# A change to a kernel

A Trainium2 kernel in raw Bass. Each change is traced through the code before it is run; then its result is given, and at the end why.

## The inputs

From the reference program:

~~~python
D_MODEL = 1024
BATCH = 1
SEQ = 256
DEPTH = 1
CHUNK = 64
D_PLE = 256
D_FF = 2816
D_CONV = 512
CONV_WIDTH = 31
N_HEADS_GLA = 4
D_GLA_K = 256
D_GLA_V = 512
HEAD_K = D_GLA_K // N_HEADS_GLA
HEAD_V = D_GLA_V // N_HEADS_GLA
GATE_RANK = 16
GATE_TAU = 16.0
D_MIX = D_CONV + D_GLA_V
D_IN = 2 * D_CONV + 2 * D_GLA_K + 2 * D_GLA_V + GATE_RANK
EPS = 1e-6
SPLIT_POINTS = (
    D_CONV,
    2 * D_CONV,
    2 * D_CONV + D_GLA_K,
    2 * D_CONV + 2 * D_GLA_K,
    2 * D_CONV + 2 * D_GLA_K + D_GLA_V,
    2 * D_CONV + 2 * D_GLA_K + 2 * D_GLA_V,
)
DEPTH_2 = 2
N_MIXERS = 2
N_A_LAYERS = (DEPTH_2 + 1) // 2
N_B_LAYERS = DEPTH_2 // 2
DA_HEADS = 8
DA_HEAD_DIM = 64
DA_V_DIM = 2 * DA_HEAD_DIM
Q_BLOCK = 128
REL_BUCKETS = 32
REL_MAX_EXACT = REL_BUCKETS // 2
REL_MAX_DIST = 128
SGU_CHUNK = 128
SGU_WIDTH = D_MODEL
SGU_GROUPS = 8
SGU_GROUP_DIM = SGU_WIDTH // SGU_GROUPS
N_MOD = 9
NEG_INF = -1e30
_drawn_inputs = setup_inputs
def setup_inputs(seed=0):
    out = dict(first_inputs(seed))
    for name, value in second_inputs(seed + 1).items():
        if name != "x":
            out[name + "_2"] = value
    return out
def setup_inputs(seed=0):
    import zlib
    import numpy as np
    out = dict(_drawn_inputs(seed))
    spreads = {}
    factors = {'conv_b': 3.447,
     'conv_ln_g': 2.671,
     'conv_ln_b': 7.12,
     'gate_b': 4.303,
     'gla_norm': 3.338,
     'ffn2_norm': 3.454,
     'ple_norm': 7.244,
     'ln_ffn1_2': 2.74,
     'ln_ffn2_2': 2.715,
     'attn_q_norm_2': 4.396,
     'attn_k_norm_2': 4.265,
     'attn_lq1_2': 64.0,
     'attn_lk1_2': 4.642,
     'attn_lq2_2': 48.104,
     'attn_subln_2': 12.989,
     'sgu_ln_g_2': 3.65,
     'sgu_ln_b_2': 25.606,
     'sgu_b_s_2': 2.712,
     'attn_lk2_2': 8.0}
    for name, (base, spread) in spreads.items():
        noise = np.random.default_rng([zlib.crc32(name.encode()), seed]).standard_normal(out[name].shape)
        drawn = base * np.exp(spread * noise) if base else spread * noise
        out[name] = __import__('jax').numpy.asarray(drawn.astype(out[name].dtype))
    for name, factor in factors.items():
        out[name] = (out[name] * factor).astype(out[name].dtype)
    return out
~~~

## The kernel

This version passes the check below. Parts that the changes do not touch are left out, as marked.

~~~python
from contextlib import ExitStack
import numpy as np
import concourse.bass as bass
from concourse import mybir
ALU = mybir.AluOpType
ACT = mybir.ActivationFunctionType
F32 = mybir.dt.float32
F32R = mybir.dt.float32r
I32 = mybir.dt.int32
AX_X = mybir.AxisListType.X
P = 128
T = 256
D = 1024
KT = D // P
F = 2816
NC = 256
STEPS = F // NC
# ... lines 18 to 20 left out
CONV = 31
# ... lines 22 to 24 left out
HA = 8
HEAD_SCALE = CHUNK ** -0.5
FILL = 2
LN_EXP = "natural_log_exp_and_others"
NB = 32
# ... lines 30 to 38 stand in the diff
assert sum(ROWS) == F // P and CH == 2 * D
STAGES = [("ffn", FFN_CHUNKS), ("mix", 14), ("ffn", FFN_CHUNKS), ("ple", 5), ("renorm", 0),
          ("ffn", FFN_CHUNKS), ("attn", 16), ("ffn", FFN_CHUNKS), ("renorm", 0),
          ("ffn", FFN_CHUNKS), ("sgu", 12), ("ffn", FFN_CHUNKS), ("renorm", 0)]
BASE = [sum(c for _, c in STAGES[:n]) for n in range(len(STAGES))]
TOTAL = sum(c for _, c in STAGES)
DEFER = (2, 7, 9, 11)
DEF_NO = [sum(m in DEFER for m in range(n)) for n in range(len(STAGES))]
# ... lines 47 to 51 left out
JOINT = [n > 0 and STAGES[n - 1][0] == "renorm" for n in range(len(STAGES))]
# ... lines 53 to 55 left out
AFTER_NO = [sum(AFTER_FFN[:n]) for n in range(len(STAGES))]
UP_NO = [sum(STEPS - (m in DEFER) for m in range(n) if STAGES[m][0] == "ffn") for n in range(len(STAGES))]
GATE_NO = [(STEPS - 1) * f for f in FFN_NO]
def rows_of(a):
    return KT if a < GATED else ROWS[(a - GATED) % 3]
def width(c):
    for n, (kind, count) in enumerate(STAGES):
# ... lines 63 to 80 stand in the diff
NCOLS = _at
X_PARTS = 4
SKEW = 384
def two_blocks(nc, a, out):
    with ExitStack() as ctx:
        def sb(name, shape, dt=F32):
            return ctx.enter_context(nc.sbuf_tensor(name, shape, dt))
        def sem(name):
            return ctx.enter_context(nc.semaphore(name))
# ... lines 90 to 93 left out
        xs = sb("xs", [P, 2, KT, T + 2], F32R)
        xs_hi, xs_lo = xs[:, 0, :, 0:T], xs[:, 1, :, 0:T]
# ... lines 96 to 103 stand in the diff
        cols = sb("cols_sb", [P, NCOLS])
        consts = sb("consts_sb", [P, 6, P])
        tri, low_mask, up_mask, ident, causal, pair_ones = (consts[:, i, :] for i in range(6))
        ones_d = sb("ones_d", [P, P])
        ones_c = sb("ones_c", [P, P])
        ones_v = sb("ones_v", [P, P])
        ones_1 = sb("ones_1", [P, P])
# ... lines 111 to 117 stand in the diff
        joint_g = sb("joint_g", [P, 2 * KT])
        joint_a = sb("joint_a", [P, 2 * KT])
# ... lines 120 to 150 left out
        q_s, k_s, log_a, e_pos, e_neg, k_exp = (carve(2 * T) for _ in range(6))
# ... lines 152 to 155 left out
        ln_mean_s, ln_rstd_s = carve(T), carve(T)
# ... lines 157 to 163 stand in the diff
        bias_t = carve(HA * SKEW).rearrange("p (h j) -> p h j", h=HA)
        top[0] = 0
        q_raw, k_raw, qk_sq, q_n, k_n = (carve(2 * T) for _ in range(5))
        va = carve(2 * T).rearrange("p (a n) -> p a n", a=2)
        logit = [carve(2 * SKEW).rearrange("p (c j) -> p c j", c=2) for _ in range(2)]
# ... lines 169 to 186 left out
        banks8 = ctx.enter_context(nc.psum_tensor("banks8", [P, 8, 2 * T], F32))
        bank = [banks8[:, i, :] for i in (0, 1, 2, 3, 4, 6, 5, 7)]
        GATE_UP_AT, DOWN_AT = (4, 6, 2), (6, 0, 4, 2)
# ... lines 190 to 194 left out
        raw_in = [sem(f"raw_in{i}") for i in range(SLOTS)]
        first_in = [sem(f"first_in{g}") for g in range(3)] + [raw_in[0]]
        first_hi, first_lo = sem("first_hi"), sem("first_lo")
        hi_ready, lo_ready, chunks_done = (sem(s) for s in ("hi_ready", "lo_ready", "chunks_done"))
        x_in = [sem(f"x_in{i}") for i in range(X_PARTS)]
        x_ready, sq_ready, ss_ready = sem("x_ready"), sem("sq_ready"), sem("ss_ready")
        log_ready, rstd_ready, t_ready = sem("log_ready"), sem("rstd_ready"), sem("t_ready")
        xhi_ready, xs_ready, sq_added = sem("xhi_ready"), sem("xs_ready"), sem("sq_added")
# ... lines 203 to 212 stand in the diff
        memsets, dve_chain = sem("memsets"), sem("dve_chain")
        out_done = sem("out_done")
        S = {}
        def ev(name):
            if name not in S:
                S[name] = sem(name)
            return S[name]
# ... lines 220 to 223 left out
        def modc(layer, m, k, n=1):
            return mod[:, layer, 8 * m + k:8 * m + k + n]
        def norm_cols(n):
# ... lines 227 to 231 left out
            layer, j = (0, n - 5) if n < 8 else (1, n - 9)
# ... lines 233 to 247 left out
        def sides(a):
            at = GATE_UP_AT[a % 3]
            return banks8[:, at:at + 2, 0:T], banks8[:, at:at + 2, T:2 * T]
        def two(t):
            return t[:, :].rearrange("p (a n) -> p a n", a=2)
# ... lines 253 to 261 stand in the diff
        OUT_BANK = [2, 4, 5, 0]
        @block.sync
        def _(sp):
            def load(c, src):
# ... lines 266 to 271 left out
                if c >= SLOTS:
                    sp.wait_ge(lo_ready, c - SLOTS + 1)
                sp.dma_start(raw[:, s, 0:width(c)].rearrange("p (k n) -> p k n", k=src.shape[1]), src)\
                    .then_inc(raw_in[s], 16)
            def over_k(w, at):
# ... lines 277 to 290 stand in the diff
                    w_in, w_down = a[f"ffn{f + 1}_w_in"][0], a[f"ffn{f + 1}_w_out"][0]
                    return w_in[:, 0:F], w_in[:, F:2 * F], w_down
                layer, j = (f - 2) // 2, f % 2 + 1
                return tuple(a[f"ffn{j}_{w}_2"][layer] for w in ("wg", "wu", "wd"))
            def ffn(n):
                gate, up, down = ffn_weights(n)
                f, c0 = FFN_NO[n], BASE[n]
                for i in range(FFN_CHUNKS):
                    if i < GATED:
                        load(c0 + i, over_k((gate, up)[i % 2], i // 2 * NC))
                    else:
                        pair, part = divmod(i - GATED, 3)
                        k0 = sum(ROWS[:part]) * P
                        w = down[k0:k0 + ROWS[part] * P, pair * NC:(pair + 1) * NC]
                        load(c0 + i, w.rearrange("(k p) n -> p k n", p=P))
# ... lines 306 to 320 stand in the diff
            sp.dma_start(cols[:, :], a["cols"]).then_inc(cols_in, 16)
            for n, (kind, _) in enumerate(STAGES):
# ... lines 323 to 325 left out
                elif kind == "mix":
                    for j, at in enumerate(MIX_COLS):
# ... lines 328 to 349 left out
            for k in range(0, KT, KT // X_PARTS):
                sp.wait_ge(x_ready, 8 * (len(STAGES) - 1) + k + KT // X_PARTS)
                sp.dma_start(out[:, k:k + KT // X_PARTS, :], x[:, k:k + KT // X_PARTS, :]).then_inc(out_done, 16)
            sp.wait_ge(out_done, 16 * X_PARTS)
        @block.gpsimd
        def _(pool):
            pool.memset(eps_col[:, :], EPS).then_inc(memsets, 1)
            pool.memset(one_col[:, :], 1.0).then_inc(memsets, 1)
            pool.memset(ones_d[:, :], 1.0 / D).then_inc(memsets, 1)
# ... lines 359 to 361 left out
            pool.memset(zero_col[:, :], 0.0).then_inc(memsets, 1)
# ... lines 363 to 384 left out
            pool.wait_ge(x_ready, 8 * 2)
# ... lines 386 to 389 left out
            for lo, n, at in ((SKEW - T, T, 0), (0, P, P)):
                src = bass.AP(skewed.tensor, P - 1 + at, [[SKEW - 1, P], [P * SKEW, HA], [1, n]])
# ... lines 392 to 400 left out
        def _(act):
# ... lines 402 to 424 left out
            def u_high(n, d, k):
                scale, shift = norm_cols(d)
# ... lines 427 to 439 left out
            def norm(n):
# ... lines 441 to 443 left out
                if not JOINT[n]:
# ... lines 445 to 474 left out
                    act.activation(rstd[:, 0:T], rstd[:, 0:T], ACT.Exp, scale=-0.5).then_inc(rstd_ready, 1)
# ... lines 476 to 478 left out
                for k in range(KT):
# ... lines 480 to 488 left out
                    if shift is None:
                        act.activation(xs_hi[:, k, :], xn[:, k, :], ACT.Copy).then_inc(xhi_ready, 1)
                    else:
                        act.activation(xs_hi[:, k, :], xn[:, k, :], ACT.Identity, bias=shift(k)).then_inc(xhi_ready, 1)
                if JOINT[n]:
                    act.wait_ge(ss_ready, n + 1)
                    total = bank[1][:, 0:T]
                    act.activation(rstd[:, T:2 * T], total, ACT.Ln, bias=eps_col[:, :]).then_inc(log_ready, 1)
                    act.wait_ge(log_ready, n + 1)
                    act.activation(rstd[:, T:2 * T], rstd[:, T:2 * T], ACT.Exp, scale=-0.5).then_inc(rstd_ready, 1)
            def ffn(n):
                f, c0 = FFN_NO[n], BASE[n]
                s0 = STEPS * f
# ... lines 502 to 504 left out
                def gate_low(s):
                    act.wait_ge(chunks_done, c0 + 2 * s + 1)
                    act.wait_ge(gu_ready, s0 + s)
                    act.activation(two(silu_g), sides(2 * s)[1], ACT.Copy).then_inc(gate_copied, 1)
                def silu_of_sum(s):
                    act.wait_ge(gate_summed, GATE_NO[n] + s)
                    act.activation(silu_g[:, :], silu_g[:, :], ACT.Silu).then_inc(silu_done, 1)
                def up_low(s):
                    act.wait_ge(chunks_done, c0 + 2 * s + 2)
                    if s0 + s:
                        act.wait_ge(gulo_ready, s0 + s)
                    act.activation(two(gu), sides(2 * s + 1)[1], ACT.Copy).then_inc(up_copied, 1)
# ... lines 517 to 543 stand in the diff
                        half = silu_g[:, j * T:(j + 1) * T]
                        bias = zero_col[:, :] if norm_cols(n)[1] is None else u_bias[:, 0, j, :]
                        ins = act.activation(half, half, ACT.Silu, bias=bias)
                    ins.then_inc(silu_done, 1)
                else:
                    split(c0 + 2)
# ... lines 550 to 556 stand in the diff
                        act.activation(lam_e[:, :], bank[1][:, SKEW:SKEW + 2], ACT.Exp).then_inc(ev("lam_exp"), 1)
                        at = COLS["final_norm"][0]
                        act.activation(joint_g[:, :], cols[:, at:at + 2 * KT], ACT.Square).then_inc(ev("joint_sq"), 1)
                        act.wait_ge(ev("joint_sq"), 1)
                        act.activation(joint_g[:, :], joint_g[:, :], ACT.Sqrt, bias=eps_col[:, :])\
# ... lines 562 to 564 left out
                for a in range(2, GATED + 1):
                    if a % 2:
                        gate_low(a // 2)
                    elif a > 2 or not d:
                        up_low(a // 2 - 1)
                    split(c0 + a + 2)
                    if a % 2:
# ... lines 572 to 578 stand in the diff
                    if a == GATED + 1 and f == 1:
                        act.wait_ge(ev("p_in"), 16)
# ... lines 581 to 587 stand in the diff
                split(c + 3)
                for pair, s in ((0, c + 4), (1, c + 6)):
                    act.wait_ge(chunks_done, c + 2 * pair + 1)
                    if pair:
                        act.wait_ge(ev("glu_done"), 1)
                    act.activation(silu_g[:, :], bank[1 + 2 * pair][:, :], ACT.Sigmoid).then_inc(ev("conv_sig"), 1)
# ... lines 594 to 598 left out
                act.activation(q_s, bank[4][:, :], ACT.Copy, scale=HEAD_SCALE).then_inc(ev("qk_copied"), 1)
                split(c + 7)
                act.wait_ge(chunks_done, c + 6)
                act.activation(k_s, bank[5][:, :], ACT.Copy).then_inc(ev("qk_copied"), 1)
                act.wait_ge(ev("glr_done"), 1)
                act.wait_ge(ev("glr_ones"), 1)
                act.activation(glr[0:16, :], bank[MISC][0:16, 0:T], ACT.Copy).then_inc(ev("glr_copied"), 1)
# ... lines 606 to 613 left out
                act.activation(e_neg, e_pos, ACT.Exp, scale=-1.0).then_inc(ev("la_act"), 1)
                act.wait_ge(ev("la_act"), 2)
                act.activation(e_pos, e_neg, ACT.Ln, bias=one_col[:, :]).then_inc(ev("la_act"), 1)
# ... lines 617 to 622 left out
                act.activation(e_neg, bank[MISC][:, :], ACT.Exp, scale=-1.0).then_inc(ev("e_done"), 1)
                split(c + 10)
                act.wait_ge(ev("cum_end"), 1)
                for i in range(8):
                    act.activation(k_exp[:, i * CHUNK:(i + 1) * CHUNK], bank[MISC][:, i * CHUNK:(i + 1) * CHUNK],
                                   ACT.Exp, scale=-1.0, bias=cum_end[:, i:i + 1]).then_inc(ev("k_exp"), 1)
                act.activation(decay, cum_end, ACT.Exp).then_inc(ev("decay"), 1)
                for m in range(2):
                    act.wait_ge(chunks_done, c + 9 + m)
                    act.activation(silu_r[:, 2 * m:2 * m + 2, :], bank[2 + m][:, :].rearrange("p (a n) -> p a n", a=2),
                                   ACT.Silu).then_inc(ev("silu_r"), 1)
# ... lines 634 to 642 left out
                for par, r in enumerate(o_rstd):
                    act.wait_ge(ev("o_ms"), par + 1)
                    act.activation(r, bank[4 + par][:, :], ACT.Ln, bias=eps_col[:, :]).then_inc(ev("o_log"), 1)
                    act.wait_ge(ev("o_log"), par + 1)
                    act.activation(r, r, ACT.Exp, scale=-0.5).then_inc(ev("o_rstd"), 1)
                for h in range(HG):
                    act.wait_ge(cs_t, h + 1)
                    act.activation(cs_hi[:, 4 + h, :], xn[:, 4 + h, :], ACT.Copy).then_inc(cs_hi_ready, 1)
# ... lines 651 to 656 left out
                for k in range(CT):
                    act.wait_ge(ev("ln_t"), k + 1)
                    act.activation(xn[:, k, :], conv_y[:, k, :], ACT.Silu, scale=col("conv_ln_g", k),
                                   bias=col("conv_ln_b", k)).then_inc(ev("ln_silu"), 1)
# ... lines 661 to 680 left out
            def attention(n):
                c = BASE[n]
                def heads(i, j):
                    e = 2 * i + j
                    for m in range(4):
                        comp, part = m % 2, m // 2
                        act.wait_ge(ev("peak"), 2 * e + part + 1)
                        seg = logit[j][:, comp, (P if part else 0):(SKEW if part else P)]
                        act.activation(seg, seg, ACT.Exp, bias=peak[j][:, m:m + 1],
                                       accum_out=total[j][:, m:m + 1]).then_inc(ev("exp"), 1)
                def turned(i, j):
                    act.wait_ge(ev("turned"), 2 * i + j + 1)
                    act.activation(attn_t, bank[MISC][:, 0:SKEW], ACT.Copy).then_inc(ev("turned_copied"), 1)
# ... lines 694 to 780 left out
            def gating(n):
# ... lines 782 to 790 left out
                for j in range(4):
# ... lines 792 to 794 left out
                    if j == 0:
                        for t in range(2):
                            act.wait_ge(ev("v_centred"), 2)
                            act.activation(xn[:, 0:4, :] if t == 0 else xn[:, 4:8, :],
                                           v_g[:, t, :].rearrange("p (a n) -> p a n", a=4), ACT.Square,
                                           accum_out=v_var[:, t:t + 1]).then_inc(ev("v_sq"), 1)
                        act.wait_ge(ev("v_sq"), 2)
                        act.activation(v_rt, v_var, ACT.Sqrt, scale=1.0 / D, bias=eps_col[:, :]).then_inc(ev("v_rt"), 1)
# ... lines 803 to 805 left out
                for k in range(KT):
                    act.wait_ge(cs_t, 12 + k + 1)
                    act.activation(cs_hi[:, k, :], xn[:, k, :], ACT.Copy).then_inc(cs_hi_ready, 1)
# ... lines 809 to 817 left out
        def _(dve):
# ... lines 819 to 839 left out
            def u_low(m, k):
                scale, shift = norm_cols(m)
# ... lines 842 to 854 left out
            def renormed(n, root):
                scale, _ = norm_cols(n)
                for k in range(KT):
                    dve.scalar_tensor_tensor(out=x[:, k, :], in0=x[:, k, :], scalar=scale(k), in1=root,
                                             op0=ALU.mult, op1=ALU.mult).then_inc(x_ready, 1)
            def norm(n):
                scale, shift = norm_cols(n)
                if n == 0:
                    dve.wait_ge(cols_in, 16)
                    first_low(0)
# ... lines 865 to 870 stand in the diff
                if STAGES[n][0] == "renorm":
# ... lines 872 to 889 left out
            def ffn(n):
                f, c0 = FFN_NO[n], BASE[n]
                s0 = STEPS * f
                d = n in DEFER
                def gate_sum(s):
                    dve.wait_ge(gate_copied, GATE_NO[n] + s)
                    dve.tensor_tensor(two(silu_g), sides(2 * s)[0], two(silu_g), ALU.add).then_inc(gate_summed, 1)
                def gu_mul(s):
                    done = UP_NO[n] + s + 1 - d
                    dve.wait_ge(up_copied, done)
                    dve.tensor_tensor(two(gu), sides(2 * s + 1)[0], two(gu), ALU.add).then_inc(up_summed, 1)
                    dve.wait_ge(up_summed, done)
                    dve.wait_ge(silu_done, s0 + s + 1)
                    dve.tensor_tensor(gu[:, :], gu[:, :], silu_g[:, :], ALU.mult).then_inc(gu_ready, 1)
# ... lines 904 to 923 stand in the diff
                        (lambda k: half_g[:, layer, 8 * (j // 2) + k:8 * (j // 2) + k + 1])
                    layer, j = (0, n - 5) if n < 8 else (1, n - 9)
                    for side in range(2):
                        for k in ks:
                            if side:
                                dve.wait_ge(side_added, KT * f + k + 1)
                            elif k == KT - 1:
                                dve.wait_ge(chunks_done, c0 + FFN_CHUNKS)
                            elif k == KT - 2:
                                dve.wait_ge(tile_done, f + 1)
                            else:
                                dve.wait_ge(chunks_done, c0 + GATED + 3 * (k // 2) + 3)
                            src = banks8[:, DOWN_AT[k // 2] + k % 2, side * T:(side + 1) * T]
                            dve.scalar_tensor_tensor(out=x[:, k, :], in0=src, scalar=factor(k), in1=x[:, k, :],
                                                     op0=ALU.mult, op1=ALU.add)\
                                .then_inc(x_ready if side else side_added, 1)
# ... lines 940 to 942 left out
                def early(pair):
# ... lines 944 to 947 left out
                    if plain:
                        dve.wait_ge(ev("plain_sq"), 8 * (nxt // 8) + 2 * pair + 2)
# ... lines 950 to 962 left out
                if d:
                    dve.wait_ge(gulo_ready, s0)
                    u_scale(n, 1, gu)
                    split(c0 + 3)
                    dve.wait_ge(silu_done, s0 + 1)
                    dve.wait_ge(u_scaled, 2 * DEF_NO[n] + 2)
                    for j in range(2):
                        half = slice(j * T, (j + 1) * T)
                        bias = zero_col[:, :] if norm_cols(n)[1] is None else u_bias[:, 1, j, :]
# ... lines 972 to 974 left out
                else:
# ... lines 976 to 979 left out
                    if JOINT[n]:
                        dve.wait_ge(t_ready, 8 * SPLIT_NO[n] + 8)
                        dve.wait_ge(rstd_ready, n + 1)
                        renormed(n - 1, rstd[:, T:2 * T])
# ... lines 984 to 996 stand in the diff
                        split(c0 + a + 2)
                        ada_part(steps)
                        gu_low(a // 2 - 1)
                    elif a <= GATED:
                        gate_sum(a // 2)
                        split(c0 + a + 2)
                        ada_part(steps)
                    else:
                        pair, part = divmod(a - GATED, 3)
# ... lines 1006 to 1038 left out
                link(dve.tensor_scalar(sub_g[:, :], col("attn_subln_2"), 1.0 - LAMBDA_INIT, None, ALU.mult))
# ... lines 1040 to 1044 left out
            def residual(n, done, banks=range(4), ks=range(KT), adds=True):
                kind = STAGES[n][0]
                layer, j = (0, n - 5) if n < 8 else (1, n - 9)
                for k in ks:
                    if k % 2 == 0:
                        dve.wait_ge(*done(k // 2))
                    src = bank[banks[k // 2]][:, (k % 2) * T:(k % 2 + 1) * T]
# ... lines 1052 to 1057 left out
                    dve.scalar_tensor_tensor(out=x[:, k, :], in0=src, scalar=factor, in1=x[:, k, :],
                                             op0=ALU.mult, op1=ALU.add).then_inc(x_ready, 1)
                    if adds and k % 2 == 0 and k > 1:
                        add_squares(n + 1, k // 2 - 1)
            def projected(n, c):
                done = lambda b: (chunks_done, c + b + 1)
# ... lines 1064 to 1072 left out
                residual(n, done, ks=range(6, KT), adds=False)
                u_low(d, 6)
                u_low(d, 7)
# ... lines 1076 to 1082 stand in the diff
                    at = COLS[g][0] + 8 * layer
                    link(dve.scalar_tensor_tensor(out=a_col[:, layer, 8 * j:8 * j + 8],
                                                  in0=modc(layer, 3 * j + 1, 0, 8), scalar=one_col[:, :],
                                                  in1=cols[:, at:at + 8], op0=ALU.add, op1=ALU.mult))
                if part == 0:
                    at = COLS["final_norm"][0] + 8 * layer
                    link(dve.tensor_tensor(joint_a[:, 8 * layer:8 * layer + 8], a_col[:, layer, 0:8], cols[:, at:at + 8],
                                           ALU.mult))
                link(dve.tensor_scalar(half_g[:, layer, 8 * part:8 * part + 8], modc(layer, 6 * part + 2, 0, 8),
                                       0.5, None, ALU.mult))
            conv_step = [0]
            def conv(count):
                for _ in range(count):
# ... lines 1096 to 1098 left out
                    pair, j, k = i // (2 * CONV), (i % (2 * CONV)) // 2, i % 2
                    k += 2 * pair
                    src = glu[:, k, j:j + T]
                    w = col("conv_w", k * CONV + j)
                    if j == 0:
                        dve.wait_ge(ev("glu_done"), pair + 1)
# ... lines 1105 to 1111 left out
            def mix(n):
# ... lines 1113 to 1115 left out
                def gated(pair):
                    dve.wait_ge(ev("glu_pad"), 1)
                    dve.wait_ge(ev("conv_sig"), pair + 1)
                    dve.wait_ge(chunks_done, c + 2 * pair + 2)
# ... lines 1120 to 1222 left out
            def attention(n):
                c = BASE[n]
                def scored(i, j):
# ... lines 1226 to 1228 left out
                    for comp in range(2):
                        dve.wait_ge(ev("logits"), e + 1)
                        src = bank[(0 if e == 7 else 4) + comp]
# ... lines 1232 to 1368 left out
        def _(pe):
# ... lines 1370 to 1456 left out
            def norm(n, after=False, within=False):
# ... lines 1458 to 1466 left out
                if AFTER_FFN[n] and d is None:
                    pe.wait_ge(x_ready, 8 * (n - 1) + 4)
                def plain(ks):
                    for k in ks:
# ... lines 1471 to 1473 left out
                            pe.wait_ge(ev("plain_sq"), 8 * (n // 8) + k + 1)
# ... lines 1475 to 1483 stand in the diff
                        pe.wait_ge(sq_added, 3 * PAIRED_NO[n] + k // 2 + 1)
# ... lines 1485 to 1487 left out
                                    skip_group_check=True)
# ... lines 1489 to 1495 stand in the diff
            def ffn(n):
                f, c0 = FFN_NO[n], BASE[n]
# ... lines 1498 to 1521 stand in the diff
                    wide_u(slot(0), GATE_UP_AT[0], n, True).then_inc(chunks_done, 1)
                    norm(n - JOINT[n], within=True)
# ... lines 1524 to 1527 left out
                else:
# ... lines 1529 to 1531 left out
                    if n == 0:
# ... lines 1533 to 1535 left out
                                  skip_group_check=True).then_inc(ev("lam_sum"), 1)
                        pe.wait_ge(ev("table_in"), 32)
# ... lines 1538 to 1544 stand in the diff
                    elif a >= 3:
                        pe.wait_ge(silu_done, s0 + a // 2)
                    wide_joined(slot(a), GATE_UP_AT[a % 3], n, False)
                if JOINT[n]:
                    pe.wait_ge(log_ready, n + 1)
# ... lines 1550 to 1558 stand in the diff
                    order = [(r, nb) for nb in range(2) for r in range(rows)] if last else \
                        [(r, nb) for r in range(rows) for nb in range(2)]
                    for r, nb in order:
                        k = k0 + r
                        if pair == 0 and nb == 0 and (k % 2 == 0):
                            pe.wait_ge(gulo_ready, s0 + k // 2 + 1)
                        ins = joined(banks8[:, DOWN_AT[pair] + nb, :], slot(a), r, nb, g_pair[:, :, k, :], k == 0,
# ... lines 1566 to 1700 left out
            def attention(n):
# ... lines 1702 to 1717 left out
                def turn(i, j):
                    e = 2 * i + j
                    pe.wait_ge(ev("attn"), 2 * e + 2)
                    if e:
                        pe.wait_ge(ev("turned_copied"), e)
                    if j == 0 and i in (1, 2):
                        pe.wait_ge(ev("sub_kept"), i)
                    for m in range(3):
                        ins = pe.matmul(bank[MISC][:, m * P:(m + 1) * P], attn[:, m * P:(m + 1) * P], ident,
                                        is_transpose=True, start=(m == 0), stop=True, skip_group_check=True)
                    ins.then_inc(ev("turned"), 1)
# ... lines 1729 to 1904 left out
def kernel(**inputs):
    import concourse.bacc as bacc
    from concourse.bass_utils import run_bass_kernel_spmd
    a = {k: np.asarray(v) for k, v in inputs.items()}
    def tiles(v):
# ... lines 1910 to 1915 stand in the diff
    consts, one_hot = shape_constants()
    arrays = {
        "x": a["x"][0].reshape(T, KT, P).transpose(2, 1, 0),
        "p": a["p"][0, 0].reshape(T, 2, P).transpose(2, 1, 0),
        "cols": np.concatenate([tiles(parts[k]) for k in COLS], 1),
        "lam": np.stack([a[k][0] for k in ("attn_lq1_2", "attn_lk1_2", "attn_lq2_2", "attn_lk2_2")], 1),
# ... lines 1922 to 1938 left out
~~~

## The check

Each version is built for the chip and then run in the instruction-level simulator with its race detector on. The run must end, and the outputs must be finite and agree with the reference within bounds. A version can fail by a data race, a semaphore race, a deadlock, NaN or inf, wrong values, a read of memory that it has not written, or a refusal by the build. The simulator fills memory that was never written with NaN and refuses most reads of bytes that still belong to an earlier tile.

## Change 1, to the kernel above

~~~diff
--- before.py
+++ after.py
@@ -30,9 +30,11 @@
 LAMBDA_INIT = 0.2
 FLT_MAX = float(np.finfo(np.float32).max)
 TINY = 1e-36
-ADA_W = 512
-ADA_FFN = 9 * D // ADA_W // 2
-ADA_PER = KT - 1
+QUADS = 4
+ADA_W = 9 * D // 2 // QUADS
+ADA_T = D // (P // QUADS)
+ADA_RING = 3
+ADA_TILES = ADA_W // P
 GATED = 2 * STEPS
 ROWS = (6, 8, 8)
 FFN_CHUNKS = GATED + 4 * len(ROWS)
@@ -63,18 +65,17 @@
         if kind == "ffn" and BASE[n] <= c < BASE[n] + count:
             return rows_of(c - BASE[n]) * NC
     return CH
-ADA_STEPS = {a: 3 if a % 2 else 2 if a in (8, 14, 20) else 1 for a in range(3, GATED)}
-ADA_STEPS.update({23: 4, 24: 3, 26: 4, 27: 3, 29: 4, 30: 3})
-_slots = [a for a in sorted(ADA_STEPS) for _ in range(ADA_STEPS[a])]
-assert len(_slots) == ADA_PER * ADA_FFN
-ADA_FROM, ADA_HALF, ADA_TO = ([_slots[ADA_PER * b + k] for b in range(ADA_FFN)] for k in (0, 2, ADA_PER - 1))
-ADA_BLOCKS = 2 * ADA_FFN
+ADA_STEPS = {a: 1 for a in range(3, GATED)}
+ADA_STEPS.update({23: 2, 24: 2, 26: 2, 27: 2, 29: 2, 30: 2, 32: 1})
+ADA_SLOT = [a for a in sorted(ADA_STEPS) for _ in range(ADA_STEPS[a])]
+assert len(ADA_SLOT) == ADA_T
+MOD_AT = {1: 0, 5: 1, 6: 2, 10: 3}
 COLS = {}
 _at = 0
 for _name, _n in [("ffn1_norm", 8), ("mix_norm", 8), ("ffn2_norm", 8), ("ple_norm", 8), ("final_norm", 8),
                   ("ln_out_2", 16), ("ln_ffn1_2", 16), ("ln_mix_2", 16), ("ln_ffn2_2", 16),
                   ("conv_b", 4), ("conv_ln_g", 4), ("conv_ln_b", 4), ("gla_norm", 4), ("conv_w", 4 * CONV),
-                  ("attn_q_norm_2", 1), ("attn_k_norm_2", 1), ("attn_subln_2", 1), ("c_2", 8),
+                  ("attn_q_norm_2", 1), ("attn_k_norm_2", 1), ("attn_subln_2", 1), ("c_2", ADA_T),
                   ("ada_b_2", 144)]:
     COLS[_name] = (_at, _n)
     _at += _n
@@ -96,8 +97,8 @@
         u_bias = sb("u_bias", [P, 2, 2, 1])
         xn = sb("xn", [P, KT, T])
         ub = sb("ub", [P, KT, T])
-        ada = sb("ada", [P, 2, 4 * ADA_W])
-        ada_acc = [sb(f"ada_acc{i}", [P, ADA_W]) for i in range(2)]
+        ada_flat = sb("ada", [P, 4 * D])
+        ada_acc = sb("ada_acc", [P, ADA_W])
         silu_g = sb("silu_g", [P, 2 * T])
         gu = sb("gu", [P, 2 * T])
         rstd = sb("rstd", [P, 2 * T])
@@ -111,7 +112,7 @@
         eps_col = sb("eps_col", [P, 1])
         one_col = sb("one_col", [P, 1])
         zero_col = sb("zero_col", [P, 1])
-        c_act = sb("c_act", [P, KT])
+        c_act = sb("c_act", [P, ADA_T])
         mod = sb("mod", [P, 2, 72])
         a_col = sb("a_col", [P, 2, 3 * KT])
         half_g = sb("half_g", [P, 2, 2 * KT])
@@ -157,7 +158,6 @@
         cum_end = carve(8)
         decay = carve(8)
         assert top[0] <= KEPT
-        ada_flat = ada[:, :, :].rearrange("p a n -> p (a n)")
         q_dec, k_neg, q_neg, k_pos, k_end = (ada_flat[:, i * 2 * T:(i + 1) * 2 * T] for i in range(5))
         silu_r = ada_flat[:, 10 * T:14 * T].rearrange("p (c t) -> p c t", c=4)
         top[0] = KEPT
@@ -203,10 +203,10 @@
         u_read, u_scaled = sem("u_read"), sem("u_scaled")
         silu_done, gu_ready, guhi_ready, gulo_ready = (sem(s) for s in ("silu_done", "gu_ready", "guhi_ready", "gulo_ready"))
         tile_done, side_added = sem("tile_done"), sem("side_added")
-        ada_in = [sem("ada_in0"), sem("ada_in1")]
+        ada_in = [sem(f"ada_in{i}") for i in range(ADA_RING)]
         gate_copied, gate_summed, up_copied, up_summed = \
             (sem(s) for s in ("gate_copied", "gate_summed", "up_copied", "up_summed"))
-        ada_first, ada_step, ada_summed, ada_stored = (sem(s) for s in ("ada_first", "ada_step", "ada_summed", "ada_stored"))
+        ada_step, ada_summed, ada_stored = (sem(s) for s in ("ada_step", "ada_summed", "ada_stored"))
         sq_folded, plain_added = sem("sq_folded"), sem("plain_added")
         cs_t, cs_hi_ready, cs_ready = sem("cs_t"), sem("cs_hi_ready"), sem("cs_ready")
         cols_in, consts_in = sem("cols_in"), sem("consts_in")
@@ -253,9 +253,8 @@
         def stat_banks(n):
             m = n + 1 if n + 1 < len(STAGES) and JOINT[n + 1] else n
             return (0, 1) if STAGES[m][0] == "ffn" else (STAT, MISC)
-        def turn_bank(b):
-            at = ADA_TO[b] + 2
-            return banks8[:, 1 if at < GATED + len(ROWS) else 2 if at < FFN_CHUNKS - len(ROWS) else 6, :]
+        def ada_slot(i):
+            return ada_flat[:, i % ADA_RING * ADA_W:(i % ADA_RING + 1) * ADA_W]
         MIX_COLS = [512, 0, 768, 256, 1024, 1280, 1536, 1792, 2048, 2304]
         SUB_BANK = [6, 6, 3, 3]
         Q_AT, K_AT, V_AT = [0, 2, 5, 8], [1, 4, 7, 10], [3, 6, 9, 11]
@@ -277,14 +276,14 @@
                 return w[:, at:at + NC].rearrange("(k p) n -> p k n", p=P)
             def over_f(w, at):
                 return w[at:at + NC, :].rearrange("(j p) n -> p j n", p=P)
-            def load_ada(f, b, half):
-                done = b + ADA_FFN * f
-                if done:
-                    sp.wait_ge(ada_step, ADA_PER * (done - 1) + (ADA_PER if half else 3))
-                at = (b + f % 2 * ADA_FFN) * ADA_W
-                src = a["ada_w_2"][f // 2, half * 512:(half + 1) * 512, at:at + ADA_W]
-                sp.dma_start(ada[:, half, :].rearrange("p (k n) -> p k n", k=4),
-                             src.rearrange("(k p) n -> p k n", p=P)).then_inc(ada_in[half], 16)
+            def load_ada(f, i):
+                step = ADA_T * f + i
+                if step >= ADA_RING:
+                    sp.wait_ge(ada_step, step - ADA_RING + 1)
+                w = a["ada_w_2"][f // 2, i * P // QUADS:(i + 1) * P // QUADS, f % 2 * QUADS * ADA_W:(f % 2 + 1) * QUADS * ADA_W]
+                for q in range(QUADS):
+                    sp.dma_start(ada_slot(step)[q * P // QUADS:(q + 1) * P // QUADS, :], w[:, q * ADA_W:(q + 1) * ADA_W])\
+                        .then_inc(ada_in[step % ADA_RING], 16)
             def ffn_weights(n):
                 f = FFN_NO[n]
                 if f < 2:
@@ -306,15 +305,13 @@
                     if f >= 4:
                         continue
                     if i == 4:
-                        if f:
-                            sp.wait_ge(x_ready, 8 * (n - JOINT[n]))
-                        load_ada(f, 0, 0)
-                        load_ada(f, 0, 1)
-                    for b in range(1, ADA_FFN):
-                        if ADA_HALF[b - 1] == i - 5:
-                            load_ada(f, b, 0)
-                        if ADA_TO[b - 1] == i - 5:
-                            load_ada(f, b, 1)
+                        if f == 1:
+                            sp.wait_ge(x_ready, 8 * n)
+                        for step in range(ADA_RING):
+                            load_ada(f, step)
+                    for step in range(ADA_RING, ADA_T):
+                        if min(ADA_SLOT[step - ADA_RING] + 5, FFN_CHUNKS - 1) == i:
+                            load_ada(f, step)
             for i in range(X_PARTS):
                 k = slice(i * KT // X_PARTS, (i + 1) * KT // X_PARTS)
                 sp.dma_start(x[:, k, :], a["x"][:, k, :]).then_inc(x_in[i], 16)
@@ -517,27 +514,6 @@
                 def gu_high(s):
                     act.wait_ge(gu_ready, s0 + s + 1)
                     act.activation(g_pair[:, 0, 2 * s:2 * s + 2, :], two(gu), ACT.Copy).then_inc(guhi_ready, 1)
-                def ada_product(b):
-                    done = b + ADA_FFN * f
-                    act.wait_ge(ada_in[0], 16 * (done + 1))
-                    act.wait_ge(ev("c_act"), 1)
-                    if done > 1:
-                        act.wait_ge(ada_summed, done - 1)
-                    act.activation(ada_acc[done % 2][:, :], ada[:, 0, 0:ADA_W], ACT.Identity, scale=c_act[:, 0:1],
-                                   bias=zero_col[:, :]).then_inc(ada_first, 1)
-                def ada_store(b):
-                    done, at = b + ADA_FFN * f, 4 * (b + f % 2 * ADA_FFN)
-                    act.wait_ge(ada_summed, done + 1)
-                    for j in range(4):
-                        part = turn_bank(b)[:, j * P:(j + 1) * P]
-                        ins = act.activation(part, part, ACT.Copy, accum_out=mod[:, f // 2, at + j:at + j + 1])
-                    ins.then_inc(ada_stored, 1)
-                def ada_work(a):
-                    for b in range(ADA_FFN) if f < 4 else ():
-                        if ADA_TO[b] + 2 == a:
-                            ada_store(b)
-                        if ADA_FROM[b] == a:
-                            ada_product(b)
                 if d:
                     act.wait_ge(u_scaled, 2 * DEF_NO[n] + 1)
                     for j in range(2):
@@ -550,7 +526,7 @@
                     act.wait_ge(chunks_done, c0 + 1)
                     act.activation(two(silu_g), sides(0)[0], ACT.Silu).then_inc(silu_done, 1)
                     if n == 0:
-                        act.activation(c_act[:, :], cols[:, COLS["c_2"][0]:COLS["c_2"][0] + KT], ACT.Silu)\
+                        act.activation(c_act[:, :], cols[:, COLS["c_2"][0]:COLS["c_2"][0] + ADA_T], ACT.Silu)\
                             .then_inc(ev("c_act"), 1)
                         act.wait_ge(ev("lam_sum"), 1)
                         act.wait_ge(ev("rows_copied"), 1)
@@ -572,7 +548,6 @@
                         silu_of_sum(a // 2)
                     else:
                         gu_high(a // 2 - 1)
-                    ada_work(a)
                 act.preload_act_table_set(LN_EXP)
                 for a in range(GATED + 1, FFN_CHUNKS):
                     split(c0 + a + 2)
@@ -581,7 +556,6 @@
                         act.activation(p_hi[:, :, :], ub[:, 0:2, :], ACT.Copy).then_inc(ev("p_hi"), 1)
                     if (a - GATED) % 3 == 1 and a > GATED + 3:
                         early(n + 1, (a - GATED) // 3 - 1)
-                    ada_work(a)
             def mix(n):
                 c = BASE[n]
                 split(c + 2)
@@ -865,6 +839,8 @@
                     first_low(1)
                 if n + 1 < len(STAGES) and JOINT[n + 1]:
                     return
+                if n in MOD_AT:
+                    modulation(MOD_AT[n] // 2, MOD_AT[n] % 2)
                 if n in DEFER:
                     split(BASE[n] + 2)
                 dve.wait_ge(rstd_ready, n + 1 - JOINT[n])
@@ -904,20 +880,23 @@
                 def gu_low(s):
                     dve.wait_ge(guhi_ready, s0 + s + 1)
                     low(g_pair[:, 1, 2 * s:2 * s + 2, :], two(gu), g_pair[:, 0, 2 * s:2 * s + 2, :]).then_inc(gulo_ready, 1)
-                ada_at = [ADA_FFN * f * ADA_PER]
+                ada_at = [ADA_T * f]
                 def ada_part(count):
                     for _ in range(count if f < 4 else 0):
-                        done, k = ada_at[0] // ADA_PER, ada_at[0] % ADA_PER + 1
-                        if k == 1:
-                            dve.wait_ge(ada_first, done + 1)
+                        step = ada_at[0]
+                        i = step - ADA_T * f
+                        w, by = ada_slot(step), c_act[:, i:i + 1]
+                        dve.wait_ge(ada_in[step % ADA_RING], 16 * QUADS * (step // ADA_RING + 1))
+                        if i:
+                            dve.wait_ge(ada_step, step)
+                            ins = dve.scalar_tensor_tensor(out=ada_acc[:, :], in0=w, scalar=by, in1=ada_acc[:, :],
+                                                           op0=ALU.mult, op1=ALU.add)
                         else:
-                            dve.wait_ge(ada_step, ada_at[0])
-                        if k == 4:
-                            dve.wait_ge(ada_in[1], 16 * (done + 1))
-                        acc = ada_acc[done % 2][:, :]
-                        dve.scalar_tensor_tensor(out=acc, in0=ada[:, k // 4, k % 4 * ADA_W:(k % 4 + 1) * ADA_W],
-                                                 scalar=c_act[:, k:k + 1], in1=acc, op0=ALU.mult, op1=ALU.add)\
-                            .then_inc(ada_step, 1)
+                            dve.wait_ge(ev("c_act"), 1)
+                            if f:
+                                dve.wait_ge(ada_summed, f)
+                            ins = dve.tensor_scalar(ada_acc[:, :], w, by, None, ALU.mult)
+                        ins.then_inc(ada_step, 1)
                         ada_at[0] += 1
                 def two_sided(ks):
                     factor = (lambda k: 0.5) if n < 5 else \
@@ -984,13 +963,12 @@
                 for a in range(2, FFN_CHUNKS):
                     steps = ADA_STEPS.get(a, 0)
                     if a == FFN_CHUNKS - 1:
-                        if f < 4:
-                            modulation(f // 2, f % 2)
                         early(2)
                         fold(xn, sq_added, 3 * PAIRED_NO[nxt], sq_folded, 2 * AFTER_NO[nxt])
                         if plain:
                             fold(ub, plain_added, 0, ev("plain_folded"), 0)
                         split(c0 + a + 2)
+                        ada_part(steps)
                     elif a <= GATED and a % 2 == 0:
                         if a > 2 or not d:
                             gu_mul(a // 2 - 1)
@@ -1076,7 +1054,14 @@
                 add_squares(n + 1, 2)
                 split(c + 5)
             def modulation(layer, part):
-                dve.wait_ge(ada_stored, ADA_FFN * (2 * layer + part + 1))
+                f = 2 * layer + part
+                dve.wait_ge(ada_summed, f + 1)
+                made = mod[:, layer, 36 * part:36 * part + 36].rearrange("p (q b) -> p b q", q=QUADS)
+                for j, b in enumerate((4, 5, 6)):
+                    n0, n1 = 4 * j, min(4 * j + 4, ADA_TILES)
+                    turned = banks8[:, b, 0:(n1 - n0) * P].rearrange("p (b q k) -> p b q k", b=n1 - n0, q=QUADS)
+                    dve.tensor_reduce(made[:, n0:n1, :], turned, AX_X, ALU.add).then_inc(ada_stored, 1)
+                dve.wait_ge(ada_stored, 3 * (f + 1))
                 at, n0, n1 = COLS["ada_b_2"][0] + 72 * layer, 36 * part, 36 * part + 36
                 link(dve.tensor_tensor(mod[:, layer, n0:n1], mod[:, layer, n0:n1], cols[:, at + n0:at + n1], ALU.add))
                 for j, g in list(enumerate(("ln_ffn1_2", "ln_mix_2", "ln_ffn2_2")))[part:2 * part + 1]:
@@ -1475,9 +1460,19 @@
                         ins = pe.matmul(bank[misc][:, 0:T], ones_d[:, :], ub[:, k, :], start=(k == 0), stop=(k == KT - 1),
                                         skip_group_check=True)
                     return ins
+                def turn(f):
+                    pe.wait_ge(ada_step, ADA_T * (f + 1))
+                    for b in range(ADA_TILES):
+                        o = banks8[:, 4 + b // 4, b % 4 * P:(b % 4 + 1) * P]
+                        ins = pe.matmul(o, ada_acc[:, b * P:(b + 1) * P], ident, is_transpose=True, start=(b % 4 == 0),
+                                        stop=True, skip_group_check=True)
+                    ins.then_inc(ada_summed, 1)
                 for k in [0, 6, 7] if AFTER_FFN[n] else [0, 2, 4, 6, 7] if PAIRED[n] else range(KT):
                     if n == 4 and k == 6:
                         plain(range(2))
+                    if k == KT - 1 and n in MOD_AT:
+                        pe.wait_ge(x_ready, 8 * (n - 1) + 6)
+                        turn(MOD_AT[n])
                     if AFTER_FFN[n] and k == 0:
                         pe.wait_ge(sq_folded, 2 * AFTER_NO[n] + 2)
                     elif PAIRED[n] and k < 6:
@@ -1489,7 +1484,9 @@
                 ins.then_inc(ss_ready, 1)
                 if joint:
                     plain([0, 6, 7] if AFTER_FFN[n] else range(2, KT)).then_inc(ss_ready, 1)
-                elif n and not after and d is None:
+                    if n == 4:
+                        turn(MOD_AT[5])
+                elif n and not after and d is None and n not in MOD_AT:
                     for _ in range(FILL):
                         pe.matmul(bank[MISC][:, :], ones_d[:, :], consts[:, 0:4, :], start=True, stop=True,
                                   skip_group_check=True)
@@ -1498,24 +1495,6 @@
                 s0 = STEPS * f
                 def slot(a):
                     return (c0 + a) % SLOTS
-                def turn(b):
-                    done, o = b + ADA_FFN * f, turn_bank(b)
-                    at = ADA_TO[b] + 2
-                    pe.wait_ge(ada_step, ADA_PER * (done + 1))
-                    if done:
-                        pe.wait_ge(ada_stored, done)
-                    if at >= FFN_CHUNKS - len(ROWS):
-                        pe.wait_ge(x_ready, 8 * n + 2)
-                    elif at >= GATED + len(ROWS):
-                        pe.wait_ge(silu_done, s0 + STEPS)
-                    for j in range(4):
-                        ins = pe.matmul(o[:, j * P:(j + 1) * P], ada_acc[done % 2][:, j * P:(j + 1) * P], ident,
-                                        is_transpose=True, start=(j == 0), stop=True, skip_group_check=True)
-                    ins.then_inc(ada_summed, 1)
-                def turned(a):
-                    for b in range(ADA_FFN) if f < 4 else ():
-                        if ADA_TO[b] + 2 == a:
-                            turn(b)
                 if n in DEFER:
                     arrived(c0)
                     pe.wait_ge(x_ready, 8 * (n - 1 - JOINT[n]) + 4)
@@ -1538,7 +1517,6 @@
                         pe.matmul(bank[1][0:HA, 0:SKEW], table, one_hot, start=False, stop=True, skip_group_check=True)\
                             .then_inc(ev("rows_mm"), 1)
                 for a in range(3 if n in DEFER else 1, GATED):
-                    turned(a)
                     arrived(c0 + a)
                     if a >= 3 and a % 2 == 0:
                         pe.wait_ge(gu_ready, s0 + a // 2 - 1)
@@ -1550,9 +1528,6 @@
                 pe.wait_ge(gu_ready, s0 + STEPS - 1)
                 for a in range(GATED, FFN_CHUNKS):
                     pair, part = divmod(a - GATED, 3)
-                    turned(a)
-                    if pair in (1, 3) and part == 0 and f < 4:
-                        pe.wait_ge(ada_stored, ADA_FFN * f + sum(at + 2 < a for at in ADA_TO))
                     arrived(c0 + a)
                     k0, rows = sum(ROWS[:part]), ROWS[part]
                     last = a == FFN_CHUNKS - 1
@@ -1910,6 +1885,7 @@
         v = v.reshape(-1, P)
         return v.T
     parts = {k: a[k] for k in COLS}
+    parts["c_2"] = np.tile(a["c_2"].reshape(ADA_T, 1, P // QUADS), (1, QUADS, 1))
     parts["conv_w"] = a["conv_w"][0].T.reshape(CT, P, CONV).transpose(0, 2, 1)
     for k in ("attn_q_norm_2", "attn_k_norm_2"):
         parts[k] = np.concatenate([a[k][0], a[k][0]])
~~~

### Trace

1. Hunks in order.
- Constants: QUADS=4, ADA_W=9·1024/2/4=1152, ADA_T=1024/32=32, ADA_RING=3, ADA_TILES=9. ADA_STEPS, ADA_SLOT, MOD_AT; COLS `c_2` 8→32.
- Buffers: `ada_flat` [P,4096], one `ada_acc` [P,1152], `c_act` [P,32].
- Semaphores: three `ada_in`; `ada_first` gone. `turn_bank` replaced by `ada_slot`.
- SP: `load_ada` issues four 32-partition DMAs per step; new schedule; `x_ready` wait only for f=1.
- ACT: ada product/store removed.
- DVE: `modulation` moves into `norm(n)`; `ada_part` rewritten; `tensor_reduce` from banks 4, 5, 6 into `mod`.
- PE: `turn(f)` in `norm`; ffn turns and two `ada_stored` waits removed; FILL excluded for MOD_AT.
- Host: `c_2` tiled four times.

2. Step counts. GATED=22, FFN_CHUNKS=34. a=3..21 gives 19, six entries of 2 give 12, a=32 gives 1: 32=ADA_T, so the assert holds. The added `ada_part(steps)` at a=33 gets 0. The call for a=32 sits in the left-out body of the final `else`; it is part 1, like 23, 26 and 29, which already had steps.

3. Space. `ada_flat` keeps 4096 floats, and 3·1152=3456 fits. Mix views end at 14·256=3584. Growth is 512+96+96=704 bytes per partition; the total cannot be formed.

4. Layout. Slot partition 32q+r holds row 32i+r, columns q·1152 to q·1152+1151. Is the scalar the matching c? `np.tile(reshape(32,1,32),(1,4,1))` becomes (32,128) then transposed, so `c_act[p,i]` = silu(c[32i+p%32]). After 32 steps `acc[p,n]` lacks only the sum over r. Transposed tile b puts column 128b+j on partition j with free index 32q+r. `tensor_reduce` over k leaves [P,b,q], written to `made[:,b,q]`, which is mod column 9q+b. The true tile is (1152q+128b)/128=9q+b. Tiles split 4, 4, 1 into banks 4, 5, 6; four tiles are 512 fp32, exactly one bank. Values agree. Operands are fp32 with one PSUM input, legal on VectorE.

5. DMA ring. A step waits `ada_in[step%3] >= 64*(step//3+1)`, and four DMAs add 64. Can the next load of a slot fill the count early? It waits `ada_step >= step-2`, so its step-3 consumer has finished, which itself waited for all 64. Step 0: target 64. Step 31: slot 1, target 704, load waits 29. Step 32 (f=1): slot 2, load waits 30. Step 127: slot 1, target 64·43=2752. The full count is what the Trainium skill's DMA page requires, with no two loads sharing a count in flight.

6. Can SP block the stream? Step 3 loads at i=8 and waits for DVE's step 0 at a=3, which needs chunk 5. Step 31 loads at i=min(29+5,33)=33 and waits for step 28 at a=29, which needs chunk 31. DVE at a=32 first splits chunk 34, issued by SP right after; that SP wait was met at a=29. No cycle.

7. Accumulator. i=0 waits `c_act` and, for f>0, `ada_summed >= f`; later steps wait `ada_step >= step`, so the DVE read-after-write is semaphore-covered. Turns run f=0 at norm(1), f=1 at the end of norm(4), f=2 at norm(6), f=3 at norm(10). Accumulations run in stages 0, 2, 5, 7. Each overwrite thus follows its turn and no `ada_summed` wait precedes its producer in a cycle.

8. Is f=1 turned twice, through norm(4) and norm(5)? ACT at JOINT n=5 waits `ss_ready` 6; norms 0..4 give 5 and the joint branch one more. PE has no separate norm(5), so the turn happens once.

9. Banks at `turn`. Norm(1) waits `x_ready` 8·0+6: k=0..5 are fully read on both sides. DOWN_AT (6,0,4,2) puts those in 6,7,0,1,4,5; remaining reads are in 2,3. Norm(6) waits 46, norm(10) 78, six into the preceding stage each. Does the statistic, open between k=6 and k=7, share banks 4..6? STAT and MISC are in left-out lines. `turn(i,j)` of attention waits `sub_kept` for i=1,2 before writing MISC while SUB_BANK is [6,6,3,3], which points to MISC=6, physical bank 5. The early statistic starts after `x_ready` +4, when only 6,7,0,1 are free, consistent with STAT at physical 7. The FILL into MISC is explicitly excluded for these n. No printed line shows a clash.

10. At norm(4) the turn follows `plain(range(2, KT))`, which waits for squares of all of stage 3's x, so the projection banks have been read. Statistics there are in banks 0 and 1.

11. Do PE's next writes overtake the reductions? `modulation` waits `ada_stored >= 3*(f+1)` before DVE does anything more in norm. The projections need xs, whose lines are partly left out; ACT's `xhi` reads `xn` under the rstd-dependent norm, and DVE's part sits after `modulation`. The wait line closes it for everything DVE signals later.

12. Deadlock between DVE norm and PE turn? DVE waits `ada_summed` before rstd. PE needs `ada_step` 32(f+1), `x_ready` +6 and k=0,6 squares; printed DVE norm lines before `modulation` produce no squares, so none is withheld.

13. Are modulation values ready in time? Part 0 of layer 0 (columns 0..35) is made at n=1; stage 5 uses 0..23. Part 1 comes at n=5, before stage 6 (24..47) and stage 7. Layer 1 part 0 comes at n=6, before joint stage 8/9; part 1 at n=10, before that stage's scaling and before 11. `half_g` part 1 (m=8) is first used in stages 7 and 11. In norm(4) DVE returns before the MOD_AT test, and n=4 is not in it.

14. Removed waits. `ada_stored` before pairs 1 and 3 guarded only turn banks. Pairs 2 and 3 reuse 4,5 and 2,3; pair 0 waits `gulo_ready` up to s0+11, after the last gate/up reads. That closes it.

15. `x_ready` wait dropped for f=2 and f=3. The printed aliases of `ada_flat` are all mix's, and mix ends before f=1's retained wait `x_ready >= 16`. Left-out carve lines could hold an attention alias; none is printed. ACT's `silu_r` over slots 2 and 3's tail follows `ss_ready`, itself after PE's wait on `ada_step` 32.

16. Weighing. Layout, counts, ring and ordering close. The riskiest new access is PE's transposes into banks 4..6 inside an open statistic, closed by `pe.wait_ge(x_ready, 8 * (n - 1) + 6)` and the inferred STAT bank. Remaining doubt lies in left-out lines (a=32's call, attention aliases). A pass is expected.

Verdict before the run: it passes the check (chance of passing: 77 in 100).

### Result

The version passed the check.

## Why change 1 passed

A near version deadlocked:

~~~text
DeadlockException: Deadlock detected!
simulate(): machine quiescent with 42 timeline(s) still parked — deadlock:
  core 0 I-1198: parked on SemWait { wait: SyncWait { sync_type: semaphore, id: 115, ant_name: Some("x_ready"), wait_mode: sem_ge_imm, wait_value: Some(16), wait_reg: None }, receive_overhead_ns: 8 }
  core 0 I-1481: parked on SemWait { wait: SyncWait { sync_type: semaphore, id: 115, ant_name: Some("x_ready"), wait_mode: sem_ge_imm, wait_value: Some(5), wait_reg: None }, receive_overhead_ns: 8 }
[cut]
~~~

From that version to this one:

~~~diff
--- before.py
+++ after.py
@@ -311,5 +311,5 @@
                             load_ada(f, step)
                     for step in range(ADA_RING, ADA_T):
-                        if ADA_SLOT[step - ADA_RING] == i - 5:
+                        if min(ADA_SLOT[step - ADA_RING] + 5, FFN_CHUNKS - 1) == i:
                             load_ada(f, step)
             for i in range(X_PARTS):
~~~

The place most easily broken is whether SP issues all 32 ada loads of an ffn. `for i in range(FFN_CHUNKS)` ends at i=33. Step 31 reuses the slot freed by step 28, and `ADA_SLOT[28]` is 29, so an unclamped schedule would place its load at i=34. The same holds for step 30, through `ADA_SLOT[27]`=29. `min(ADA_SLOT[step - ADA_RING] + 5, FFN_CHUNKS - 1) == i` puts both at i=33, and their waits, `ada_step` 28 and 29, are met by DVE work up to a=29.

The near version's `== i - 5` never matched for these two steps. The second DVE step at a=30 would then wait for `ada_in[0]` at 64·11=704, with only 640 ever coming. Residual tiles k=0..3 are probably added by then (the calls of `two_sided` are in left-out lines), which would fit the message's unmet `x_ready` wait for 5. The wait for 16 is likely Pool's `pool.wait_ge(x_ready, 8 * 2)`. The `ada_in` wait does not stand in the printed part of the message, so that link comes from the code. The deciding rule also comes from the code: every step waited for must have a load inside the loop's range.

The trace in hindsight. The forecast was right. Step 6 decided it: it evaluated "i=min(29+5,33)=33" and the wait for step 28. It did not say that without the clamp steps 30 and 31 have no load, and it never checked step 30.

Step 15 is false in "over slots 2 and 3's tail": the ring has slots 0, 1 and 2. `silu_r` covers columns 2560 to 3583: slot 2 from 2560 to 3455, then 128 columns past the ring.

Step 9 guessed STAT and MISC. Steps 2, 6, 11 and 15 leaned on left-out lines. The pass settles these doubts for the simulator only; a chip was not run.

To carry over. When a load schedule is tied to a consumer's slot plus a fixed lead, evaluate the last entries against the issuing loop's range and confirm that every waited-for step is issued exactly once.
